# A change to a kernel

A Trainium2 kernel in Tile. Each change is traced through the code before it is run; then its result is given, and at the end why.

## The inputs

From the reference program:

~~~python
D_MODEL = 1024
BATCH = 1
SEQ = 256
DEPTH = 2
CHUNK = 64
HEAD_DIM = 64
EPS = 1e-6
ATTN_HEADS = 8
ATTN_WIDTH = ATTN_HEADS * HEAD_DIM
LEFT_CHUNKS = 8
BAND_CHUNKS = LEFT_CHUNKS + 1
BAND_LEN = BAND_CHUNKS * CHUNK
MAX_REL = 128
REL_TABLE = MAX_REL + CHUNK
SSM_WIDTH = D_MODEL // 4
SSM_GROUP = 16
SSM_GROUPS = SSM_WIDTH // SSM_GROUP
SSM_STATE = 64
DT_MIN = 1e-3
DT_MAX = 1e-1
RET_HEADS = 4
RET_WIDTH = RET_HEADS * HEAD_DIM
ROPE_BASE = 10000.0
MIX_WIDTH = ATTN_WIDTH + SSM_WIDTH + RET_WIDTH
IN_WIDTH = 3 * ATTN_WIDTH + SSM_WIDTH + 4 * RET_WIDTH
N_GROUPS = 4
EXPERTS_PER_GROUP = 8
N_EXPERTS = N_GROUPS * EXPERTS_PER_GROUP
TOP_K = 2
EXPERT_FF = 256
kernel_name = "hybrid_streaming_encoder_hmoe"
~~~

The reference program's inputs, by name, type and shape:

~~~text
x: float32 [1, 256, 1024]
c: float32 [1, 1024]
norm1_g: float32 [2, 1024]
norm2_g: float32 [2, 1024]
w_ada: float32 [2, 1024, 6144]
b_ada: float32 [2, 6144]
w_in: float32 [2, 1024, 2816]
attn_rel_bias: float32 [2, 8, 192]
ssm_a_re: float32 [2, 16, 64]
ssm_a_im: float32 [2, 16, 64]
ssm_log_dt: float32 [2, 16]
ssm_b_re: float32 [2, 16, 64, 16]
ssm_b_im: float32 [2, 16, 64, 16]
ssm_c_re: float32 [2, 16, 16, 64]
ssm_c_im: float32 [2, 16, 16, 64]
ssm_d: float32 [2, 256]
ssm_w_glu: float32 [2, 256, 256]
ssm_b_glu: float32 [2, 256]
ret_gn_g: float32 [2, 256]
w_out: float32 [2, 1024, 1024]
moe_w_group: float32 [2, 1024, 4]
moe_b_group: float32 [2, 4]
moe_w_expert: float32 [2, 1024, 32]
moe_b_expert: float32 [2, 32]
moe_w_gate: float32 [2, 32, 1024, 256]
moe_w_up: float32 [2, 32, 1024, 256]
moe_w_down: float32 [2, 32, 256, 1024]
final_g: float32 [1024]
~~~

## The kernel

This version passes the check below. Parts that the changes do not touch are left out, as marked.

~~~python
import collections
import contextlib
import numpy as np
import concourse.bacc as bacc
import concourse.bass as bass
import concourse.tile as tile
from concourse import mybir
from concourse.bass_utils import run_bass_kernel_spmd
F32 = mybir.dt.float32
F32R = mybir.dt.float32r
BF16 = mybir.dt.bfloat16
I32 = mybir.dt.int32
AF = mybir.ActivationFunctionType
ALU = mybir.AluOpType
AX = mybir.AxisListType
L = 2
S = 256
D = 1024
NE = 32
CAP = 64
EPS = 1e-6
PRIO = 200
NW = 6
NW2 = 8
NW3 = 1
FILL = (0, 1, 2, 3, 5, 6)
def _cols(spec):
    out, o = {}, 0
    for n, w in spec:
        out[n] = (o, o + w)
        o += w
    return out, o
PAR, NPAR = _cols([("bglu", 2), ("dskip", 2), ("gng", 2), ("bre", 256), ("bim", 256), ("cre", 256), ("cim", 256),
                   ("wglu", 512)])
PRB, NPRB = _cols([("rb", 40), ("wr", 320)])
CST, NCST = _cols([("c", 8), ("g1n", 16), ("g2n", 16), ("bada", 96), ("are", 16), ("aim", 16), ("ldt", 16),
                   ("ident", 128), ("tri", 128), ("iota", 64), ("d8", 8), ("cos", 64), ("sin", 64),
                   ("t16", 16)])
def body(tc, I, O, dbg=None, depth=L):
    nc = tc.nc
    V, G, A, PE, SP = nc.vector, nc.gpsimd, nc.scalar, nc.tensor, nc.sync
    with tc.tile_pool(name="cp", bufs=1) as cp, tc.tile_pool(name="ring", bufs=NW) as ring, \
            tc.tile_pool(name="pp", bufs=2, space=bass.MemoryType.PSUM) as pp:
        cnt = [0]
        def nm(s):
            cnt[0] += 1
            return f"{s}_{cnt[0]}"
        BUFS = {"mix": {"early": 3, "b2": 11, "bT": 2, "r4": 2, "big": 2, "b4": 4, "y2": 8, "b1": 6, "wh": 5,
                        "mx": 4, "smx": 4},
                "moe": {"ring2": NW2, "ring3": NW3, "big": 2, "b4": 2, "b2": 9, "y2": 5, "b1": 8, "cw": 3, "keep": 2},
                "prep": {"b1": 4}, "fin": {"big": 1, "b4": 1}}
        FIRST = {"mix": {"early", "par", "b2", "bT", "uT", "r4"}, "moe": {"ring2"}, "prep": set(), "fin": set()}
        now = [None, None, None]
        @contextlib.contextmanager
        def phase(name):
            with tc.tile_pool(name=nm(name), bufs=1, reuse_waits="tile") as a, \
                    tc.tile_pool(name=nm(name), bufs=1, reuse_waits="tile") as b:
                now[:] = name, a, b
                yield
        def sb(shape, tag, dt=F32):
            name, a, b = now
            return (a if tag in FIRST[name] else b).tile(shape, dt, name=nm(tag), tag=tag, bufs=BUFS[name].get(tag, 1))
        def tagged(tag):
            return lambda shape, dt=F32: sb(shape, tag, dt)
        b4, b2, y2, b1_, keep = (tagged(t) for t in ("b4", "b2", "y2", "b1", "keep"))
        def big(dt=F32):
            return sb([128, 2048], "big", dt)
        def early(dt=F32):
            return sb([128, 2048], "early", dt)
        def ps(tag):
            return pp.tile([128, 512], F32, name=nm(tag), tag=tag, bufs=2)
        def wload(src, t=None):
            if t is None:
                t = ring.tile([128, 2048], F32, name=nm("w"), tag="w")
            SP.dma_start(t, src)
            return t
        def dump(name, ap):
            if dbg is not None and name in dbg:
                SP.dma_start(O[name], ap)
        def load_ada(l, g):
            return [wload(I["w_ada"][l, k * 128:(k + 1) * 128, g * 2048:(g + 1) * 2048]) for k in range(8)]
        def load_ada_slot(l, g, k, t=None):
            return wload(I["w_ada"][l, k * 128:(k + 1) * 128, g * 2048:(g + 1) * 2048], t)
        ahead = {}
        def load_win(l, i):
            return ahead.pop((l, i), None) or wload(I["win"][l, i])
        def load_wout(l, j):
            t = ring.tile([128, 2048], F32, name=nm("w"), tag="w")
            SP.dma_start(t.rearrange("p (k n) -> p k n", k=2),
                         I["w_out"][l, j * 256:(j + 1) * 256].rearrange("(k p) n -> p k n", p=128))
            return t
        turn = [0]
        def wslot():
            i = turn[0] % (NW + NW2 + NW3)
            turn[0] += 1
            if i < NW2:
                return sb([128, 2048], "ring2")
            if i < NW2 + NW:
                return ring.tile([128, 2048], F32, name=nm("w"), tag="w")
            return sb([128, 2048], "ring3")
        def load_gu(l, e, i):
            t = wslot()
            SP.dma_start(t, I["wgu"][l, e, i])
            return t.rearrange("p (k n) -> p k n", k=4)
        def load_wd(l, e):
            t = wslot()
            SP.dma_start(t.rearrange("p (k n) -> p k n", k=2), I["moe_w_down"][l, e].rearrange("(k p) n -> p k n", p=128))
            return t.rearrange("p (c n) -> p c n", c=4)
        def part_gu(l, e, k):
            t = b2([128, 512])
            A.dma_start(t, I["wgu"][l, e, k // 4][:, k % 4 * 512:(k % 4 + 1) * 512])
            return t
        def part_wd(l, e, f, h):
            t = b2([128, 512])
            A.dma_start(t, I["moe_w_down"][l, e, f * 128:(f + 1) * 128, h * 512:(h + 1) * 512])
            return t
        cst = cp.tile([128, NCST], F32, name="cst")
        A.dma_start(cst, I["cst"])
        ada0 = load_ada(0, 0)
        x = cp.tile([128, 2, 1024], F32, name="x")
        A.dma_start(x, I["x"].rearrange("o (t p) d -> p (o t) d", p=128))
        par, prb = {}, {}
        def load_par(l, eng):
            par[l] = sb([128, NPAR], "par")
            eng.dma_start(par[l], I["par"][l])
        def load_prb(l, eng):
            prb[l] = cp.tile([128, NPRB], F32, name=f"prb{l}", tag="prb")
            eng.dma_start(prb[l], I["prb"][l])
        load_prb(0, A)
        def C(n):
            return cst[:, CST[n][0]:CST[n][1]]
        def Pm(l, n):
            if n in PRB:
                return prb[l][:, PRB[n][0]:PRB[n][1]]
            if n in PAR:
                return par[l][:, PAR[n][0]:PAR[n][1]]
            w = (CST[n][1] - CST[n][0]) // L
            return cst[:, CST[n][0] + l * w:CST[n][0] + (l + 1) * w]
        ident = C("ident")
        mhalf = cp.tile([128, 16], F32, name="mhalf")
        G.memset(mhalf, -0.5)
        ones_bf = cp.tile([128, 128], BF16, name="ones_bf")
        G.memset(ones_bf, 1.0)
        tri_bf = cp.tile([128, 128], BF16, name="tri_bf")
        V.tensor_copy(tri_bf, C("tri"))
        th = cp.tile([128, 8], F32, name="cth")
        A.activation(th, C("c"), AF.Tanh, scale=0.5)
        c1 = cp.tile([128, 8], F32, name="cc1")
        V.scalar_tensor_tensor(c1, th, 1.0, C("c"), op0=ALU.add, op1=ALU.mult)
        V.tensor_scalar(c1, c1, 0.5, None, op0=ALU.mult)
        modT = [cp.tile([128, 48], F32, name=f"modT{l}") for l in range(L)]
        def ada_mm(acc, k, w):
            for t in range(4):
                PE.matmul(acc[32 * t:32 * t + 32, :], c1[:, k:k + 1].to_broadcast([128, 32]), w[:, t * 512:(t + 1) * 512],
                          start=(k == 0), stop=(k == 7), tile_position=(0, 32 * t))
        def ada(l, g, wt):
            acc = ps("ac")
            for k in range(8):
                ada_mm(acc, k, wt[k])
            ada_finish(l, g, ada_row(acc))
        ada_acc = {}
        def ada_slot(l, j):
            g, k = 1 + j // 8, j % 8
            if k == 0:
                ada_acc[l, g] = ps("ac")
            acc = ada_acc[l, g]
            w = ahead.pop((l, "ada", j), None) or load_ada_slot(l, g, k)
            ada_mm(acc, k, w)
            if k == 7:
                ada_acc[l, g] = ada_row(acc)
        def ada_row(acc):
            row = y2([128, 512])
            A.activation(row, acc, AF.Copy)
            return row
        def ada_finish(l, g, row):
            tp = ps("tr")
            for f in range(4):
                PE.transpose(tp[:, f * 128:(f + 1) * 128], row[:, f * 128:(f + 1) * 128], ident)
            V.tensor_tensor(modT[l][:, g * 16:(g + 1) * 16].rearrange("p (t f) -> p t f", t=4),
                            tp.rearrange("p (f t r) -> p t f r", f=4, t=4)[:, :, :, 0],
                            Pm(l, "bada")[:, g * 16:(g + 1) * 16].rearrange("p (t f) -> p t f", t=4), op=ALU.add)
        def mod(l, i):
            return modT[l][:, i * 8:(i + 1) * 8]
        def gate_row(l, i, dst, h):
            p = ps("tr")
            for f in range(4):
                col = modT[l][:, i * 8 + h * 4 + f:i * 8 + h * 4 + f + 1]
                PE.matmul(p[:, f * 128:(f + 1) * 128], col.to_broadcast([128, 128]), ident, start=True, stop=True)
            A.activation(dst[:, h * 512:(h + 1) * 512], p, AF.Copy)
        def rsqrt(v, w, tag):
            y = sb([128, w], tag + "y")
            G.tensor_tensor(y, v, mhalf[:, :w], op=ALU.pow)
            t = sb([128, w], tag + "t")
            V.tensor_tensor(t, y, y, op=ALU.mult)
            V.scalar_tensor_tensor(t, t, -0.5, v, op0=ALU.mult, op1=ALU.mult)
            V.scalar_tensor_tensor(y, t, 1.5, y, op0=ALU.add, op1=ALU.mult)
            return y
        def row_squares(ss, h, t, scr):
            A.activation(scr, x[:, t, h * 512:(h + 1) * 512], AF.Square, accum_out=ss[:, t, h:h + 1])
        def mean_square(ss):
            v = sb([128, 2], "ssv")
            V.tensor_tensor(v, ss[:, :, 0], ss[:, :, 1], op=ALU.add)
            V.tensor_scalar(v, v, 1.0 / D, EPS, op0=ALU.mult, op1=ALU.add)
            return v
        def rms_scale(scr):
            ss = sb([128, 2, 2], "ss")
            for h in range(2):
                for t in range(2):
                    row_squares(ss, h, t, scr)
            return rsqrt(mean_square(ss), 2, "rr")
        def rms(dst):
            r = rms_scale(dst[:, 0, 0:512])
            V.tensor_scalar(dst[:, 0], x[:, 0], r[:, 0:1], None, op0=ALU.mult)
            A.activation(dst[:, 1], x[:, 1], AF.Copy, scale=r[:, 1:2])
        def round_(dst, src, scale):
            MAGIC = 12582912.0
            V.tensor_scalar(dst, src, scale, MAGIC, op0=ALU.mult, op1=ALU.add)
            V.tensor_scalar(dst, dst, -MAGIC, None, op0=ALU.add)
        LN2H, LN2L = 0.693359375, -2.12194440e-4
        COEF = [1.0 / 5040, 1.0 / 720, 1.0 / 120, 1.0 / 24, 1.0 / 6, 0.5, 1.0]
# ... lines 221 to 247 left out
        TWO_PI = 6.283185307179586
# ... lines 249 to 252 left out
        PI = 3.1415925
        def mod2pi(dst, src, n):
            round_(n, src, 1.0 / TWO_PI)
            V.scalar_tensor_tensor(dst, n, -C1, src, op0=ALU.mult, op1=ALU.add)
            V.scalar_tensor_tensor(dst, n, -C2, dst, op0=ALU.mult, op1=ALU.add)
            V.scalar_tensor_tensor(dst, n, -C3, dst, op0=ALU.mult, op1=ALU.add)
            V.tensor_scalar(dst, dst, PI, -PI, op0=ALU.min, op1=ALU.max)
        def sincos(sn, cs, ang, half, neg=False):
            A.activation(sn, ang, AF.Sin, scale=(-1.0 if neg else 1.0))
            A.activation(half, ang, AF.Sin, scale=0.5)
            V.tensor_tensor(half, half, half, op=ALU.mult)
            V.tensor_scalar(cs, half, -2.0, 1.0, op0=ALU.mult, op1=ALU.add)
        fine_c = cp.tile([128, 16, 16], F32, name="fine_c")
        fine_s = cp.tile([128, 16, 16], F32, name="fine_s")
        crs_c = cp.tile([128, 16, 16], F32, name="crs_c")
        crs_s = cp.tile([128, 16, 16], F32, name="crs_s")
        radius = cp.tile([128, 16], F32, name="radius")
        co_re = cp.tile([128, 16], F32, name="co_re")
        co_im = cp.tile([128, 16], F32, name="co_im")
# ... lines 272 to 274 left out
            live = sb([128, 16], "live")
# ... lines 276 to 278 left out
            V.tensor_tensor(zr, C("are"), dt, op=ALU.mult)
# ... lines 280 to 297 left out
            V.tensor_tensor(m2, C("are"), C("are"), op=ALU.mult)
# ... lines 299 to 302 left out
            V.tensor_tensor(t, nr, C("are"), op=ALU.mult)
# ... lines 304 to 306 left out
            V.tensor_tensor(t, ni, C("are"), op=ALU.mult)
# ... lines 308 to 321 left out
        def s5_layer_prep(l):
# ... lines 323 to 327 left out
            for q in range(2):
                b1 = b1_([128, 8, 32])
                b2 = b1_([128, 8, 32])
                V.tensor_tensor(b1, bre, (cr, ci)[q], op=ALU.mult)
                V.tensor_tensor(b2, bim, (ci, cr)[q], op=ALU.mult)
                V.tensor_tensor(b1, b1, b2, op=(ALU.subtract, ALU.add)[q])
                z = sb([128, 2, 128], "bT")
                p = ps("tr")
                b1f = b1.rearrange("p t c -> p (t c)")
                for h in range(2):
                    PE.transpose(p[:, h * 128:(h + 1) * 128], b1f[:, h * 128:(h + 1) * 128], ident)
# ... lines 339 to 345 left out
        def s5(l, prep, uT, yT):
            E_, z_, end = {}, {}, {}
            def tables(st):
                q = l * 8 + st
                E = E_[st] = b2([128, 2, 256])
# ... lines 351 to 364 left out
            def inner(st0):
                bus = [ps("sc").rearrange("p (h s) -> p h s", h=2) for _ in range(2)]
                for c in range(2):
                    for i, bu in enumerate(bus):
                        o, h = 32 * ((st0 + i) % 4), st0 // 4
                        PE.matmul(bu[:, c], prep[0][c][o:o + 32, h, :], uT[o:o + 32, h, :], start=True, stop=True,
                                  tile_position=(o, 0))
                for i, bu in enumerate(bus):
                    scan(st0 + i, bu)
            def scan(st, bu):
                q = l * 8 + st
                E = E_.pop(st)
                m1 = b2([128, 2, 256])
                m2 = b2([128, 2, 256])
                V.tensor_tensor(m1, bu, E[:, 0, None, :].to_broadcast([128, 2, 256]), op=ALU.mult)
                V.tensor_tensor(m2, bu, E[:, 1, None, :].to_broadcast([128, 2, 256]), op=ALU.mult)
# ... lines 381 to 384 left out
                for c in range(2):
                    V.tensor_tensor_scan(w[:, c], r, m1[:, c], 0.0, ALU.mult, ALU.add)
                z1 = b2([128, 2, 256])
                z2 = m1
                V.tensor_tensor(z1, w, E[:, 0, None, :].to_broadcast([128, 2, 256]), op=ALU.mult)
                V.tensor_tensor(z2, w, E[:, 1, None, :].to_broadcast([128, 2, 256]), op=ALU.mult)
                z_[st] = z1, z2
            def outer(st):
                if st == 0:
                    end["y"] = ps("ac").rearrange("p (h s) -> p h s", h=2)
                z1, z2 = z_.pop(st)
                o = 32 * (st % 4)
                dst = end["y"][o:o + 32, st // 4, :]
                s32 = slice(st * 32, st * 32 + 32)
                ops = ((Pm(l, "cre")[:, s32], z1[:, 0]), (Pm(l, "cre")[:, s32], z2[:, 1]),
                       (prep[1][:, s32], z1[:, 1]), (Pm(l, "cim")[:, s32], z2[:, 0]))
                for i, (a, b) in enumerate(ops):
                    PE.matmul(dst, a, b, start=(i == 0), stop=(i == 3), tile_position=(0, o))
# ... lines 403 to 417 left out
            def glu():
                v, t, tf, vf = end["v"]
                zp = ps("sc").rearrange("p (h s) -> p h s", h=2)
                wg = Pm(l, "wglu").rearrange("p (k n) -> p k n", k=2)
                for f in range(2):
                    for k in range(2):
                        PE.matmul(zp[:, f], wg[:, k, f * 128:(f + 1) * 128], v[:, k], start=(k == 0), stop=(k == 1))
                for f in range(2):
                    A.activation(t[:, f], zp[:, f], AF.Tanh, bias=prep[2][:, f:f + 1])
                V.scalar_tensor_tensor(tf, tf, 1.0, vf, op0=ALU.add, op1=ALU.mult)
                A.activation(yT[0][:, 4:6, :], t, AF.Copy)
                G.tensor_tensor(yT[1][:, 4:6, :], t, yT[0][:, 4:6, :].bitcast(F32), op=ALU.subtract)
# ... lines 430 to 433 left out
            def scores(hp):
                scs = [ps("sc") for _ in range(2)]
                for a, b, q0, k1 in ((0, 256, 128, 256), (256, 384, 0, 128)):
                    for j, sc in enumerate(scs):
                        o = slice(64 * j, 64 * j + 64)
                        PE.matmul(sc[:, a:b], qT[o, hp, q0:q0 + 128], kT[o, hp, 0:k1], start=True, stop=True,
                                  tile_position=(64 * j, 0))
                for j, sc in enumerate(scs):
                    softmax(2 * hp + j, sc)
# ... lines 443 to 455 left out
            def turn(h):
                s = s_.pop(h)
                tp = ps("tr")
                PE.transpose(tp[:, 0:128], s[:, 256:384], ident)
                PE.transpose(tp[:, 128:256], s[:, 0:128], ident)
                PE.transpose(tp[:, 256:384], s[:, 128:256], ident)
                pT = p_[h] = y2([128, 512])
                A.activation(pT[:, 0:384], tp[:, 0:384], AF.Copy)
# ... lines 464 to 477 left out
        def retention(l, qkr, vgr, yT):
            cos = C("cos").rearrange("p (t f) -> p t f", t=2)
            sin = C("sin").rearrange("p (t f) -> p t f", t=2)
            T_ = {}
            def start():
                T_["q"], T_["k"] = (y2([128, 2, 256]) for _ in range(2))
                dect = ring.tile([128, 2048], F32, name=nm("w"), tag="w")
                SP.dma_start(dect[:, 0:1536], I["decay"])
                T_["dec"] = dect[:, 0:1536].rearrange("p (h s) -> p h s", h=4)
                T_["s"] = early()[:, 0:1536].rearrange("p (h s) -> p h s", h=4)
            def rope(t):
                a = T_["a", t] = y2([128, 16, 32])
                b = y2([128, 8, 2, 32])
                qv = qkr[:, t].rearrange("p (h f) -> p h f", f=32)
                qv2 = qkr[:, t].rearrange("p (h j f) -> p h j f", j=2, f=32)
                sb8 = sin[:, t, None, :].to_broadcast([128, 8, 32])
                V.tensor_tensor(a, qv, cos[:, t, None, :].to_broadcast([128, 16, 32]), op=ALU.mult)
                V.tensor_tensor(b[:, :, 0, :], qv2[:, :, 1, :], sb8, op=ALU.mult)
                V.tensor_tensor(b[:, :, 1, :], qv2[:, :, 0, :], sb8, op=ALU.mult)
                av = a.rearrange("p (h j) f -> p h j f", j=2)
                V.tensor_tensor(av[:, :, 0, :], av[:, :, 0, :], b[:, :, 0, :], op=ALU.subtract)
                V.tensor_tensor(av[:, :, 1, :], av[:, :, 1, :], b[:, :, 1, :], op=ALU.add)
            def turn(t):
                af = T_.pop(("a", t)).rearrange("p h f -> p (h f)")
                tp = ps("tr")
                for c in range(4):
                    PE.transpose(tp[:, c * 128:(c + 1) * 128], af[:, c * 128:(c + 1) * 128], ident)
                tk = slice(t * 128, (t + 1) * 128)
                for i, n in enumerate("qk"):
                    A.activation(T_[n][:, :, tk], tp[:, i * 256:(i + 1) * 256].rearrange("p (c s) -> p c s", c=2), AF.Copy)
            def scores(c):
                scs = [ps("sc") for _ in range(2)]
                kTr, qTr = T_["k"], T_["q"]
                for a, b, k0, q0 in ((0, 256, 0, 0), (256, 384, 128, 128)):
                    for j, sc in enumerate(scs):
                        o = slice(64 * j, 64 * j + 64)
                        PE.matmul(sc[:, a:b], kTr[o, c, k0:k0 + 128], qTr[o, c, q0:256], start=True, stop=True,
                                  tile_position=(64 * j, 0))
                for j, sc in enumerate(scs):
                    V.tensor_tensor(T_["s"][:, 2 * c + j, :], sc[:, 0:384], T_["dec"][:, 2 * c + j, :], op=ALU.mult)
# ... lines 518 to 559 left out
        def split_w(w):
            par_[0] += 1
            with tc.high_priority(offset=PRIO):
                wh = sb([128, 2, 512], "wh", F32R)
                A.activation(wh[:, 0], w, AF.Copy)
                lo_eng[par_[0] % len(lo_eng)].tensor_tensor(wh[:, 1], w, wh[:, 0].bitcast(F32), op=ALU.subtract)
            return wh
        THREE = ((0, 0), (0, 1), (1, 0))
# ... lines 568 to 584 left out
            def done(t):
                with tc.high_priority(offset=PRIO):
                    evac(t, pt[t])
# ... lines 588 to 599 left out
        def rms_x():
            xn = early().rearrange("p (t d) -> p t d", t=2)
            rms(xn)
            return xn
        def mixing(l, pre, xn):
            todo = collections.defaultdict(list)
            def at(g, f, *args):
                todo[g].append((f, args))
            def run(g):
                for f, args in todo.pop(g, ()):
                    f(*args)
            with tc.manual_schedule(engines={mybir.EngineType.PE}):
# ... lines 612 to 653 left out
                def get_win(b):
                    def get(k):
                        i = 1 + 2 * b + k // 4
                        if k % 4 == 0:
                            win[i] = load_win(l, i).rearrange("p (k n) -> p k n", k=4)
                        return win[i][:, k % 4, :]
                    return get
                for st in range(0, 8, 2):
                    for i in range(2 if st else 0):
                        at(4 * st - 4 + i, tables, st + i)
                    at(2 + 4 * st, inner, st)
# ... lines 665 to 668 left out
                for j in range(early_ada, 16):
                    g = 2 + int((j - early_ada) * 36 / (16 - early_ada))
                    at(g, ada_slot, l, j)
                    if j % 8 == 7:
                        at(g + 1, lambda i: ada_finish(l, i, ada_acc[l, i]), 1 + j // 8)
                qkr = sb([128, 2, 512], "r4")
                vgr = sb([128, 2, 512], "r4")
# ... lines 676 to 686 left out
                at(29, rout, 1)
                qT = b4([128, 4, 256])
                kT = b4([128, 4, 256])
                v = b4([128, 2, 512])
                att = {}
                def attend():
                    bias = wload(I["bias"][l])
                    G.memset(bias.rearrange("p (h j k) -> p h j k", h=8, j=2)[0:64, :, 1, 64:128], -1e30)
                    att["s"], att["t"], att["m"] = attention(l, qT, kT, v, bias, yT)
                at(31, attend)
                for c in range(2):
                    at(34 + 2 * c, lambda c: att["s"](c), c)
                for h in range(3):
                    at(37 + h, lambda h: att["t"](h), h)
                def to_token(dst):
                    return lambda t, p: A.activation(dst[:, t], p, AF.Copy)
                def to_q(t, p):
                    A.activation(qT[:, 2 * t:2 * t + 2, :], p.rearrange("p (f s) -> p f s", f=2), AF.Copy, scale=0.125)
                def to_k(t, p):
                    A.activation(kT[:, 2 * t:2 * t + 2, :], p.rearrange("p (f s) -> p f s", f=2), AF.Copy)
                for b, (turned, evac) in enumerate(((False, to_token(qkr)), (False, to_token(vgr)), (True, to_q), (True, to_k),
                                                    (False, to_token(v)))):
                    product(h2, get_win(b), range(8), turned, evac, lambda i: run(8 * b + i))
                for g in sorted(todo):
                    run(g)
                lo_eng[:] = V, G, G
                wo = [load_wout(l, j).rearrange("p (k n) -> p k n", k=2) for j in (2, 3, 0, 1)]
                wo = wo[2:] + wo[:2]
                gr1 = b4([128, 1024])
                gr2 = cp.tile([128, 1024], F32, name=nm("gr2"), tag="gr2")
                bank = []
                def out_w(h):
                    return lambda k: wo[k // 2][:, k % 2, h * 512:(h + 1) * 512]
                def out_chunk(k):
                    bank[:] = product(yT, out_w(0), [k], False, None, lambda i: None, banks=list(bank) or None, last=False)
                fill = [(out_chunk, (k,)) for k in (6, 7, 4, 5)]
                fill += [(gate_row, (l, i, d, h)) for i, d in ((2, gr1),) for h in range(2)]
# ... lines 724 to 732 left out
                def to_x(h):
                    hs = slice(h * 512, (h + 1) * 512)
                    def evac(t, p):
                        tmp = y2([128, 512])
                        V.tensor_tensor(tmp, p, gr1[:, hs], op=ALU.mult)
                        V.tensor_tensor(x[:, t, hs], x[:, t, hs], tmp, op=ALU.add)
                    return evac
                route_prep(l)
                product(yT, out_w(0), range(4), False, to_x(0), lambda i: None, banks=bank)
                ss = cp.tile([128, 2, 2], F32, name=nm("ss"), tag="ss")
                squares.append(ss)
                scr = y2([128, 512])
                for t in range(2):
                    row_squares(ss, 0, t, scr)
                product(yT, out_w(1), (4, 5, 6, 7, 0, 1, 2, 3), False, to_x(1), lambda i: route_bias(l) if i == 1 else None)
            dump(f"xm{l}", x)
            return gr2
        a2s, rbs = {}, {}
        squares = []
        def route_prep(l):
            wr = Pm(l, "wr").rearrange("p (k n) -> p k n", k=8)
            sh2 = mod(l, 3)
            a2 = a2s[l] = cp.tile([128, 8], F32, name=nm("a2"), tag="a2")
            V.scalar_tensor_tensor(a2, mod(l, 4), 1.0, Pm(l, "g2n"), op0=ALU.add, op1=ALU.mult)
            p = ps("tr")
            for k in range(8):
                PE.matmul(p[0:40, 0:1], wr[:, k, :], sh2[:, k:k + 1], start=(k == 0), stop=(k == 7))
            lc = cp.tile([40, 1], F32, name=nm("lc"), tag="lc")
            A.activation(lc, p[0:40, 0:1], AF.Copy)
            V.tensor_tensor(wr, wr, a2.unsqueeze(2).to_broadcast([128, 8, 40]), op=ALU.mult)
            rbs[l] = lc
        def route_bias(l):
            p = ps("tr")
            PE.matmul(p[:, 0:40], rbs[l].to_broadcast([40, 128]), ident[0:40, 0:40], start=True, stop=True)
            V.tensor_tensor(Pm(l, "rb"), Pm(l, "rb"), p[:, 0:40], op=ALU.add)
        def route(l, filler, scaled):
# ... lines 769 to 771 left out
            def turned(h, t):
                xT[h, t] = b2([128, 512])
                p = ps("tr")
                for c in range(4):
                    PE.transpose(p[:, c * 128:(c + 1) * 128], x[:, t, (4 * h + c) * 128:(4 * h + c + 1) * 128], ident)
                return p
            def logits(h, t):
                for c in range(4):
                    PE.matmul(pl[:, t * 40:(t + 1) * 40], xT[h, t][:, c * 128:(c + 1) * 128], wr[:, 4 * h + c, :],
                              start=(h + c + t == 0), stop=(h == 1 and c == 3), skip_group_check=True)
            ss = squares.pop()
            scr = y2([128, 512])
            row_squares(ss, 1, 0, scr)
            for h, t in ((0, 0), (0, 1), (1, 0)):
# ... lines 786 to 790 left out
            filler(1)
            scr = y2([128, 512])
            V.tensor_tensor_reduce(scr, x[:, 1, 512:1024], x[:, 1, 512:1024], 1.0, 0.0, op0=ALU.mult, op1=ALU.add,
                                   accum_out=ss[:, 1, 1:2])
# ... lines 795 to 806 left out
            def flat(a):
                return a.rearrange("p n e -> p (n e)")
            def wide(a):
                return a.unsqueeze(2).to_broadcast([128, 10, 8])
            def first_max(src, tag):
                m = sb([128, 10], tag + "m")
                V.tensor_reduce(m, src, axis=AX.X, op=ALU.max)
                at_ = sb([128, 10, 8], tag + "a")
                V.tensor_tensor(at_, src, wide(m), op=ALU.is_equal)
                V.tensor_tensor(at_, at_, C("d8")[:, None, :].to_broadcast([128, 10, 8]), op=ALU.mult)
                f = sb([128, 10], tag + "f")
                V.tensor_reduce(f, at_, axis=AX.X, op=ALU.max)
                return m, at_, f
# ... lines 820 to 826 left out
            def experts_of(a, w):
                return a.rearrange("p (t g) e -> p t g e", t=2)[:, :, 0:4, 0:w]
# ... lines 829 to 873 left out
        def matrix(D_, posm, blk, lo=0, hi=8):
            for t in range(2):
                V.tensor_tensor(D_[:, t, lo * CAP:hi * CAP].rearrange("p (e s) -> p e s", s=CAP),
                                C("iota")[:, None, :].to_broadcast([128, hi - lo, CAP]),
                                posm[:, t, blk * 8 + lo:blk * 8 + hi].unsqueeze(2).to_broadcast([128, hi - lo, CAP]),
                                op=ALU.is_equal)
        def experts(posm, comb, xhi, xlo, a2, sh2, gr2, l, ahead=True, D0=None, between=None):
            hg, Dm = {}, {}
            def gather(blk):
                Dm[blk] = b4([128, 2, 512], F32R)
                matrix(Dm[blk], posm, blk)
                gathered(blk, slice(0, 512), 1)
            def gathered(blk, ss, n):
                pc = {}
                w = ss.stop - ss.start
                for c0 in range(0, 8, n):
                    for i in range(0, 4, 2):
                        for c in range(c0, c0 + n):
# ... lines 892 to 894 left out
                            for t in range(2):
                                PE.matmul(pc[c], (xlo if i else xhi)[:, t, cs], Dm[blk][:, t, ss], start=(i + t == 0), stop=(i + t == 3))
                    for c in range(c0, c0 + n):
                        if (blk, c) not in hg:
                            hg[blk, c] = b2([128, 512])
                        h = hg[blk, c][:, ss]
                        if c % 2 or n > 1 and c in (0, 2):
                            A.activation(h, pc[c], AF.Identity, bias=sh2[:, c:c + 1], scale=a2[:, c:c + 1])
                        else:
                            V.tensor_scalar(h, pc[c], a2[:, c:c + 1], sh2[:, c:c + 1], op0=ALU.mult, op1=ALU.add)
            def kept(pr):
                return keep if ahead and pr == 7 else b1_
            def slots(pr):
                blk, po, e0 = pr // 4, pr % 4 * 128, pr * 2
                Dc = b1_([128, 2, 128])
                for t in range(2):
                    G.tensor_tensor(Dc[:, t].rearrange("p (e s) -> p e s", e=2),
                                    Dm[blk][:, t, po:po + 128].bitcast(F32).rearrange("p (e s) -> p e s", e=2),
                                    comb[:, t, e0:e0 + 2].unsqueeze(2).to_broadcast([128, 2, CAP]), op=ALU.mult)
                tp = ps("tr")
                for t in range(2):
                    PE.transpose(tp[:, t * 128:(t + 1) * 128], Dc[:, t], ident)
                cw = sb([128, 1], "cw")
                V.tensor_reduce(cw, tp[:, 0:256], axis=AX.X, op=ALU.add)
                sT = kept(pr)([128, 256], F32R)
                V.tensor_scalar(sT, tp[:, 0:256], 0.0, None, op0=ALU.is_gt)
                return cw, sT
            def gate_up(pr, cw, mid=None):
                blk, po, e0 = pr // 4, pr % 4 * 128, pr * 2
                gu = ps("mm")
                w = {}
                order = [(k, j) for j in range(2) for k in range(8)]
                if ahead:
                    for i in range(2):
                        for j in range(2):
                            w[j, i] = load_gu(l, e0 + j, i)
                    order.sort()
                for k, j in order:
                    if mid and (k, j) == (4, 0):
                        mid()
                    o = 64 * j
                    PE.matmul(gu[o:o + 64, :], hg[blk, k][:, po + o:po + o + 64],
                              w[j, k // 4][:, k % 4] if ahead else part_gu(l, e0 + j, k),
                              start=(k == 0), stop=(k == 7), tile_position=(0, o))
                si = b1_([128, 256])
                A.activation(si, gu[:, 0:256], AF.Silu)
                act = b1_([128, 256])
                V.scalar_tensor_tensor(act, gu[:, 256:512], cw, si, op0=ALU.mult, op1=ALU.mult)
                return act
            def turned(act, pr):
                tq = ps("tr")
                for f in range(2):
                    PE.transpose(tq[:, f * 128:(f + 1) * 128], act[:, f * 128:(f + 1) * 128], ident)
                aT = kept(pr)([128, 256])
                A.activation(aT, tq[:, 0:256], AF.Copy)
                return aT
            def down(pr, aT):
                e0 = pr * 2
                yp = [ps("sc") for _ in range(2)]
                order = [(h, f, j) for j in range(2) for h in range(2) for f in range(2)]
                if ahead:
                    wd = [load_wd(l, e0 + j) for j in range(2)]
                    order.sort()
                for h, f, j in order:
                    o = 64 * j
                    PE.matmul(yp[h][o:o + 64, :], aT[:, f * 128 + o:f * 128 + o + 64],
                              wd[j][:, 2 * f + h] if ahead else part_wd(l, e0 + j, f, h),
                              start=(f == 0), stop=(f == 1), tile_position=(0, o))
                return yp
            def outputs(yp, end=False):
                out = []
                for h in range(2):
                    y = y2([128, 512])
                    V.tensor_tensor(y, yp[h], gr2[:, h * 512:(h + 1) * 512], op=ALU.mult)
                    if end and h:
                        out.append((y, None))
                        continue
                    yh = y2([128, 512], F32R)
                    yl = y2([128, 512], F32R)
                    A.activation(yh, y, AF.Copy)
                    V.tensor_tensor(yl, y, yh.bitcast(F32), op=ALU.subtract)
                    out.append((yh, yl))
                return out
            def scatter(sT, ys):
                for h, (yh, yl) in enumerate(ys):
                    hs = slice(h * 512, (h + 1) * 512)
                    for t in range(2):
                        p = ps(("ac", "tr")[h])
                        to = sT[:, t * 128:(t + 1) * 128]
                        if yl is None:
                            PE.matmul(p, to.bitcast(F32), yh, start=True, stop=True)
                        else:
                            PE.matmul(p, to, yh, start=True, stop=False)
                            PE.matmul(p, to, yl, start=False, stop=True)
                        V.tensor_tensor(x[:, t, hs], x[:, t, hs], p, op=ALU.add)
            if not ahead:
                for pr in range(16):
                    if pr % 4 == 0:
                        gather(pr // 4)
                    cw, sT = slots(pr)
                    scatter(sT, outputs(down(pr, turned(gate_up(pr, cw), pr))))
                return
            sTs, ys, aT = {}, {}, {}
            def front(pr, mid=None):
                cw, sTs[pr] = slots(pr)
                return gate_up(pr, cw, mid)
            def run(prs):
                with tc.manual_schedule(engines={mybir.EngineType.PE}):
                    for pr in prs:
# ... lines 1004 to 1017 left out
                        if tight or pr == 8:
                            scatter(sTs[pr - 1], ys[pr - 1])
                        else:
                            if pr - 2 in ys and pr != 9:
                                scatter(sTs[pr - 2], ys[pr - 2])
# ... lines 1023 to 1029 left out
            run(range(8, 16))
        def moe(l, gr2, more):
            turn[0] = 0
            nxt = [(k, load_ada_slot(l + 1, 0, k, wslot())) for k in range(8)] if more else []
            acc = ps("ac") if more else None
            rows = [(l, 5, gr2, h) for h in range(2)]
            def filler(n):
                if rows and n > 1:
                    for a in rows:
                        gate_row(*a)
                    del rows[:]
                for k, w in nxt[:n]:
                    ada_mm(acc, k, w)
                    if k == 7:
                        ada_finish(l + 1, 0, ada_row(acc))
                del nxt[:n]
            sh2, a2 = mod(l, 3), a2s[l]
            xhi = big(F32R).rearrange("p (t d) -> p t d", t=2)
            xlo = big(F32R).rearrange("p (t d) -> p t d", t=2)
            def scaled(r):
                for t in range(2):
                    for h in range(2):
                        hs = slice(h * 512, (h + 1) * 512)
                        if t and h:
                            G.tensor_scalar(xhi[:, t, hs], x[:, t, hs], r[:, t:t + 1], None, op0=ALU.mult)
                        else:
                            A.activation(xhi[:, t, hs], x[:, t, hs], AF.Copy, scale=r[:, t:t + 1])
            with tc.manual_schedule(engines={mybir.EngineType.PE, mybir.EngineType.DVE}):
                posm, comb, cmi, r, weights = route(l, filler, scaled)
                D0 = b4([128, 2, 512], F32R)
                matrix(D0, posm, 0, 0, 4)
                for h in range(2):
# ... lines 1062 to 1067 left out
            def overflow():
                n = nc.values_load(cmi[0:1, 0:1], min_val=0, max_val=S)
                with tc.If(n > CAP):
                    posr = sb([128, 2, 32], "posr")
                    V.tensor_copy(posr, posm)
                    with tc.For_i(0, S // CAP - 1, 1):
                        V.tensor_scalar(posr, posr, -float(CAP), None, op0=ALU.add)
                        experts(posr, comb, xhi, xlo, a2, sh2, gr2, l, ahead=False)
            experts(posm, comb, xhi, xlo, a2, sh2, gr2, l, D0=D0, between=overflow)
            if more:
                fetch(l + 1)
        def fetch(n):
            for j in range(6):
                ahead[n, "ada", j] = load_ada_slot(n, 1, j)
            ahead[n, 0] = load_win(n, 0)
        with phase("prep"):
            s5_prep()
        for l in range(depth):
            more = l + 1 < depth
            with phase("mix"):
                if l == 0:
                    xn0 = rms_x()
                    ada(l, 0, ada0)
                gr2 = mixing(l, lambda: s5_layer_prep(l), xn0 if l == 0 else None)
            with phase("moe"):
                moe(l, gr2, more)
            if more:
                load_prb(l + 1, SP)
        with phase("fin"):
            fg = b4([128, 1024])
            A.dma_start(fg, bass.AP(tensor=I["final_g"].tensor, offset=0, ap=[[0, 128], [1, 1024]]))
            o = big().rearrange("p (t d) -> p t d", t=2)
            r = rms_scale(o[:, 0, 0:512])
            for h in range(2):
                hs = slice(h * 512, (h + 1) * 512)
                for t in range(2):
                    V.scalar_tensor_tensor(o[:, t, hs], x[:, t, hs], r[:, t:t + 1], fg[:, hs], op0=ALU.mult, op1=ALU.mult)
                    SP.dma_start(O["out"].rearrange("o (t p) d -> p (o t) d", p=128)[:, t, hs], o[:, t, hs])
def _constants():
    f = np.float32
    p = np.arange(128)
    inv = f(10000.0) ** (-np.arange(32, dtype=f) / f(32))
    ang = (np.arange(S, dtype=f)[:, None] * inv[None, :]).astype(f)
    cos = np.cos(ang).astype(f).reshape(2, 128, 32).transpose(1, 0, 2).reshape(128, 64)
    sin = np.sin(ang).astype(f).reshape(2, 128, 32).transpose(1, 0, 2).reshape(128, 64)
    lg = np.log1p(-np.exp2(-5.0 - np.arange(4, dtype=np.float64)))
    dec = np.zeros((128, 4, 384), f)
# ... lines 1115 to 1124 left out
    }
    return out, dec.reshape(128, -1)
def prepare(inp):
    f = np.float32
    inp = {k: np.asarray(v) for k, v in inp.items()}
    def col(a, n):
        return a.reshape(n, 128).T
    def states(a):
        return a.reshape(L, 8, 2, 64).transpose(2, 3, 0, 1).reshape(128, 16)
    cst = np.zeros((128, NCST), f)
    vals, dec = _constants()
    vals["c"] = col(inp["c"][0], 8)
    vals["are"] = states(inp["ssm_a_re"])
    vals["aim"] = states(inp["ssm_a_im"])
    vals["ldt"] = states(np.broadcast_to(inp["ssm_log_dt"][:, :, None], (L, 16, 64)))
    vals["g1n"] = col(inp["norm1_g"], 16)
    vals["g2n"] = col(inp["norm2_g"], 16)
    vals["bada"] = col(inp["b_ada"], 96)
    for n, (a, b) in CST.items():
        cst[:, a:b] = vals[n]
    par = np.zeros((L, 128, NPAR), f)
    prb = np.zeros((L, 128, NPRB), f)
    for l in range(L):
        wr = np.concatenate([inp["moe_w_expert"][l], inp["moe_w_group"][l], np.zeros((D, 4), f)], axis=1)
        rb = np.concatenate([inp["moe_b_expert"][l], inp["moe_b_group"][l], np.full(4, -1e30, f)])
        v = {"bglu": col(inp["ssm_b_glu"][l], 2), "dskip": col(inp["ssm_d"][l], 2), "gng": col(inp["ret_gn_g"][l], 2),
             "rb": np.broadcast_to(rb, (128, 40)), "wr": wr.reshape(8, 128, 40).transpose(1, 0, 2).reshape(128, 320),
             "wglu": inp["ssm_w_glu"][l].reshape(2, 128, 256).transpose(1, 0, 2).reshape(128, 512)}
        for n, src, perm in (("bre", "ssm_b_re", (0, 1, 2)), ("bim", "ssm_b_im", (0, 1, 2)),
                             ("cre", "ssm_c_re", (0, 2, 1)), ("cim", "ssm_c_im", (0, 2, 1))):
            a = inp[src][l].transpose(perm).reshape(8, 2, 64, 16)
            z = np.zeros((2, 64, 8, 2, 16), f)
            for j in range(2):
                z[j, :, :, j, :] = a[:, j].transpose(1, 0, 2)
            v[n] = z.reshape(128, 256)
        for n, (a, b) in PAR.items():
            par[l][:, a:b] = v[n]
        for n, (a, b) in PRB.items():
            prb[l][:, a:b] = v[n]
    w = inp["w_in"]
    win = np.empty((L, 11, 128, 2048), f)
    def cols(l, a, b):
        return w[l][:, a:b].reshape(8, 128, b - a).transpose(1, 0, 2)
    for l in range(L):
        win[l, 0] = cols(l, 1536, 1792).reshape(128, 2048)
        for j, a in enumerate((1792, 2304, 0, 512, 1024)):
            c = cols(l, a, a + 512)
            for i in range(2):
                win[l, 1 + 2 * j + i] = c[:, 4 * i:4 * i + 4].reshape(128, 2048)
    rb = inp["attn_rel_bias"]
    q = np.arange(128)[:, None]
    k = np.arange(128)[None, :]
    off = np.clip(k - 128 - q, -128, 63) + 128
    dia = np.clip(k - q, -128, 63) + 128
    bias = np.stack([rb[:, :, off], rb[:, :, dia]], axis=2)
    bias = np.ascontiguousarray(bias.transpose(0, 3, 1, 2, 4)).reshape(L, 128, 2048)
    wgu = np.empty((L, NE, 2, 128, 4, 512), f)
    for n, o in (("moe_w_gate", 0), ("moe_w_up", 256)):
        wgu[..., o:o + 256] = inp[n].reshape(L, NE, 2, 4, 128, 256).transpose(0, 1, 2, 4, 3, 5)
    return {"x": inp["x"], "cst": cst, "par": par, "prb": prb, "decay": dec, "w_ada": inp["w_ada"], "win": win, "bias": bias,
            "w_out": inp["w_out"], "wgu": wgu.reshape(L, NE, 2, 128, 2048), "moe_w_down": inp["moe_w_down"],
            "final_g": inp["final_g"]}
def kernel(**inputs):
    arrays = prepare(inputs)
    nc = bacc.Bacc("TRN2", target_bir_lowering=False, num_devices=1)
    I = {}
    feed = {}
    for n, a in arrays.items():
        a = np.ascontiguousarray(a)
        feed[f"in_{n}_dram"] = a
        I[n] = nc.dram_tensor(f"in_{n}_dram", a.shape, mybir.dt.from_np(a.dtype), kind="ExternalInput").ap()
    O = {"out": nc.dram_tensor("out_0_dram", (1, S, D), F32, kind="ExternalOutput").ap()}
    with tile.TileContext(nc) as tc:
        body(tc, I, O)
    r = run_bass_kernel_spmd(nc, [feed], core_ids=[0])
    return r.results[0]["out_0_dram"]
~~~

## The check

Each version is built for the chip and then run in the instruction-level simulator with its race detector on. The run must end, and the outputs must be finite and agree with the reference within bounds. A version can fail by a data race, a semaphore race, a deadlock, NaN or inf, wrong values, a read of memory that it has not written, or a refusal by the build. The simulator fills memory that was never written with NaN and refuses most reads of bytes that still belong to an earlier tile. Tile gives a tile its slot at its first write; tiles of one tag take their slots in the order in which the code first writes them, while other ready work may be reordered; a deadlock over slots is found when the kernel is built.

## Change 1, to the kernel above

~~~diff
--- before.py
+++ after.py
@@ -47,7 +47,7 @@
             return f"{s}_{cnt[0]}"
         BUFS = {"mix": {"early": 3, "b2": 11, "bT": 2, "r4": 2, "big": 2, "b4": 4, "y2": 8, "b1": 6, "wh": 5,
                         "mx": 4, "smx": 4},
-                "moe": {"ring2": NW2, "ring3": NW3, "big": 2, "b4": 2, "b2": 9, "y2": 5, "b1": 8, "cw": 3, "keep": 2},
+                "moe": {"ring2": NW2, "ring3": NW3, "big": 2, "b4": 2, "b2": 8, "y2": 5, "b1": 8, "cw": 3, "keep": 2},
                 "prep": {"b1": 4}, "fin": {"big": 1, "b4": 1}}
         FIRST = {"mix": {"early", "par", "b2", "bT", "uT", "r4"}, "moe": {"ring2"}, "prep": set(), "fin": set()}
         now = [None, None, None]
~~~

### Trace

1. One hunk. `BUFS["moe"]["b2"]` goes from 9 to 8. It touches the tag "b2" in the second pool of the "moe" phase, whose tiles are `[128, 512]` fp32, 2 KiB per partition. No PSUM bank, shape, index or operand changes. SBUF use falls by 2 KiB, so no space sum is needed.

2. Writers of "b2" tiles in the moe phase, from the printed lines:
 - `xT[h, t] = b2([128, 512])` in `route`, four tiles.
 - `hg[blk, c] = b2([128, 512])` in `gathered`, eight tiles a block.
 - `t = b2([128, 512])` in `part_gu` and in `part_wd`, reached only when `ahead` is False.

3. `route`: are eight slots enough for `xT`? The keys (0,0), (0,1), (1,0), (1,1) take four slots. The printed reader is the matmul in `logits`, which comes before `posm` exists. All four are free before the first `hg` write. Four is under eight.

4. The main path, `ahead=True`. Block 0 writes `hg[0, 0..7]`, which fills all eight slots. `gate_up` reads `hg[blk, k][:, po + o:po + o + 64]` for pr 0 to 3, with `po` = 0, 128, 256, 384, so every tile lives until pr 3. Weights here come from `load_gu` through `wslot`, with tags "ring2", "w" and "ring3", and need no "b2" slot. `hg[1, 0]` now has to wait for the last read of a block 0 tile in pr 3. The placement of the next gather relative to that read is in the left-out lines of `run` and `gathered`, so this path is not decided from the print.

5. The overflow path. `overflow` is handed over as `between=overflow`. Its call is not printed, since it lies in the left-out part of `experts`. Its body is traced inside `tc.If(n > CAP)` and `tc.For_i(0, S // CAP - 1, 1)`, three trips, and calls `experts(..., ahead=False)`. The branch is a runtime one, so the build schedules the body and gives out its slots whatever `n` turns out to be.

6. That body by hand, pr = 0. `gather(0)` calls `gathered(0, slice(0, 512), 1)`. For c = 0 to 7, `hg[0, c] = b2(...)` is written by `A.activation(h, pc[c], ...)` or `V.tensor_scalar(h, pc[c], ...)`. That makes eight first writes, in code order, and eight slots held. `slots(0)` uses "b1", "cw" and PSUM "tr" only.

7. `gate_up(0, cw)` follows, with `order = [(k, j) for j in range(2) for k in range(8)]`, unsorted. The first matmul is (k, j) = (0, 0). Its moving operand is `part_gu(l, e0 + j, k)`, a ninth "b2" tile written by `A.dma_start(t, I["wgu"][l, e, k // 4][...])`. Can this tile take its slot ahead of an `hg` tile? Tiles of one tag are first written in the order the code writes them, and the code writes all eight `hg[0, c]` first. It cannot jump ahead.

8. Can any `hg[0, c]` be released so the ninth tile gets a slot? `hg[0, 0]` is read by the matmul (0, 0) of pr 0, and that matmul also reads the ninth tile. For k = 1 to 7, `hg[0, k]` is read by matmul (k, 0), which needs its own `part_gu` tile, written later in the tag's order than the ninth. Each `hg[0, k]` is also read at j = 1 and by pr 1, 2 and 3, all with later `part_gu` tiles. No `hg` tile can be released before the ninth tile is written. The DMA waits for a slot, the slot waits for the matmul, and the matmul waits for the DMA.

9. Does the count agree with the passing constant? With 9 slots, eight hold `hg` and one is left. Each `part_gu` tile (16 a pair) and each `part_wd` tile (8 a pair) has one matmul as its only reader, so they pass through the spare slot one at a time. At pr = 4, `hg[1, 0..7]` take slots released after pr 3. The same holds at pr = 12 to 15, the last block. The need is exactly 8 + 1 = 9, and the change removes the spare slot.

10. Remaining places. `down` with `part_wd` needs the same spare slot while `hg` is live for pr 0 to 2 of a block, but the cycle of step 8 comes earlier. The "mix" entry `"b2": 11` is a separate pool and is untouched. A smaller slot count adds waits on reuse and removes no instruction, so no unordered access arises from the printed lines.

11. Weighing. The cycle of step 8 holds on every schedule, because it comes from nine tiles of one tag being live at once in eight slots. It does not depend on the data, because a deadlock over slots is found when the kernel is built. It rests on `overflow` being traced. The value 9, matching the need of that body, supports this. A stall in the main path (step 4) is only possible and would be of the same kind. The forecast is a deadlock over "b2" slots, reported at build at the first `part_gu` load of the overflow loop.

Verdict before the run: it deadlocks (chance of passing: 4 in 100).

### Result

The version deadlocked.

~~~text
DeadlockException: Deadlock detected!
Tile b4_1055_3977 (needed by I-3978, InstTensorTensor from kernel.py::876) is waiting for a slot of tag 'b4' of pool 'moe_361' (bufs=2); all of that tag's slots are held by b4_661_2883, b4_858_3430.
Tile b2_683_2953 (needed by I-2954, InstDMACopy from kernel.py::111) is waiting for a slot of tag 'b2' of pool 'moe_361' (bufs=8); all of that tag's slots are held by b2_663_2891, b2_665_2898, b2_667_2905, b2_669_2912, b2_671_2919, b2_673_2926, b2_675_2933, b2_677_2940.
If the tiles on a line above must be live at the same time, raise bufs= for their tag or give some of them another tag.
  line 1197, in kernel: with tile.TileContext(nc) as tc:
~~~

## Trying a fix

Steps 7 and 8 found this. b2_663_2891 to b2_677_2940 are the eight `hg[0, c]` tiles, and b2_683_2953 is the first `part_gu` tile. The waiting b4_1055_3977 follows from it: b4_661_2883 and b4_858_3430 stay held. Weight parts need slots outside "b2", without new space.

~~~diff
--- before.py
+++ after.py
@@ -108,9 +108,9 @@
             return t.rearrange("p (c n) -> p c n", c=4)
         def part_gu(l, e, k):
-            t = b2([128, 512])
+            t = y2([128, 512])
             A.dma_start(t, I["wgu"][l, e, k // 4][:, k % 4 * 512:(k % 4 + 1) * 512])
             return t
         def part_wd(l, e, f, h):
-            t = b2([128, 512])
+            t = y2([128, 512])
             A.dma_start(t, I["moe_w_down"][l, e, f * 128:(f + 1) * 128, h * 512:(h + 1) * 512])
             return t
~~~

"b2" then holds only the eight `hg` tiles in the overflow body. Each part tile has one matmul as reader and passes through "y2", whose five slots have the same size; the previous pair's `scatter` precedes it in the code, so running in code order always frees a slot. No space is added. The remaining risk is block 2 to block 3 in the left-out lines of `run`, which this deadlock may have hidden. Chance of passing: 88 in 100.

The patched version passed the check.

The run confirms that eight "b2" slots are enough once the part tiles use "y2", and that the feared fault between blocks 2 and 3 does not appear; the patched version was not run on a chip. Neither of the patch's two changed lines was run without the other. That the main path leaves "y2" slots free where `between` is called rests on left-out lines; only the passing run shows it. The patch cures the fault for the check and keeps the 2 KiB saving. It ties part loads to "y2" slots that `outputs` also uses.

## Why change 1 failed

The rule used in step 7 is stated with the check and applied by the build: tiles of one tag are first written in code order. The deciding point is that a tile whose reader also reads held tiles of that tag needs a slot beside theirs. Before the change the ninth slot was that place, and the part tiles passed through it in turn while all eight `hg` tiles of a block were live. The wait for a "b4" slot is likely a consequence of the same cycle, since later work stands behind it.

On a chip. The build stops while the instructions are being ordered, so no program exists and nothing reaches a chip.

The trace in hindsight. The forecast was right, by the real cause. Step 8 decided it, and the count of step 9 holds for the layout in which part tiles share "b2" with `hg`. Step 9 says too much where it sends all part tiles through the one spare slot: in the last pair of a block the `hg` tiles have their last reads, and the later part tiles can take those slots as well. The need of nine is unchanged.

Step 5 rested on the unprinted call of `between`; the waiting DMA, in `part_gu`, shows that the body was traced. Step 3 rested partly on left-out lines of `route`, and step 4 left the main path open. The patched version settles both for the check: `xT` and the main path fit in eight slots. The trace did not foresee the "b4" line. The second need of step 10, in `part_wd`, is met by "y2" in the patched version.

To carry over. Before lowering `bufs` for a tag, count the tiles of that tag live at once on every traced path, a rarely taken `tc.If` body included. Long-lived tiles plus a streamed operand of the same tag that the same matmul reads need one slot more than the long-lived tiles alone.
